# A change to a kernel

A Trainium2 kernel in Tile. Each change is traced through the code before it is run; then its result is given, and at the end why.

## The inputs

From the reference program:

~~~python
D_MODEL = 1024
BATCH = 1
SEQ = 1024
DEPTH = 2
N_A_LAYERS = DEPTH // 2
N_B_LAYERS = DEPTH - N_A_LAYERS
HG_HEADS = 8
HG_DIM = D_MODEL // HG_HEADS
HG_CHUNK = 32
SW_Q_HEADS = 16
SW_KV_HEADS = 4
SW_HEAD_DIM = D_MODEL // SW_Q_HEADS
SW_GROUP = SW_Q_HEADS // SW_KV_HEADS
SW_WINDOW = 128
REL_BUCKETS = 32
REL_MAX_DIST = 128
FFN_DIM = 2816
CONV_WIDTH = 3
ALPHA = (2.0 * DEPTH) ** 0.25
BETA = (8.0 * DEPTH) ** -0.25
LN_EPS = 1e-5
RMS_EPS = 1e-6
kernel_name = "yoco_hgrn2_swa_sink_convffn"
_drawn_inputs = setup_inputs
def setup_inputs(seed: int = 0) -> dict:
    key = jax.random.key(seed)
    ks = jax.random.split(key, 24)
    D, F = D_MODEL, FFN_DIM
    kv_dim = SW_KV_HEADS * SW_HEAD_DIM
    nrm = jax.random.normal
    x = nrm(ks[0], (BATCH, SEQ, D), jnp.float32)
    hgrn_w_in = nrm(ks[1], (N_A_LAYERS, D, 4 * D), jnp.float32) * D ** -0.5
    hgrn_w_in = hgrn_w_in.at[..., 2 * D:3 * D].multiply(BETA)
    hgrn_lb_logits = nrm(ks[2], (N_A_LAYERS + 1, D), jnp.float32) * 0.5
    hgrn_gnorm_w = 1.0 + 0.02 * nrm(ks[3], (N_A_LAYERS, HG_DIM), jnp.float32)
    hgrn_w_out = nrm(ks[4], (N_A_LAYERS, D, D), jnp.float32) * D ** -0.5 * BETA
    swa_w_q = nrm(ks[5], (N_B_LAYERS, D, D), jnp.float32) * D ** -0.5
    swa_sinks = nrm(ks[6], (N_B_LAYERS, SW_Q_HEADS), jnp.float32) * 0.5
    swa_w_out = nrm(ks[7], (N_B_LAYERS, D, D), jnp.float32) * D ** -0.5 * BETA
    shared_w_kv = nrm(ks[8], (D, 2 * kv_dim), jnp.float32) * D ** -0.5
    shared_w_kv = shared_w_kv.at[:, kv_dim:].multiply(BETA)
    rel_bias = nrm(ks[9], (REL_BUCKETS, SW_Q_HEADS), jnp.float32) * 0.5
    ffn_w_in = nrm(ks[10], (DEPTH, D, 2 * F), jnp.float32) * D ** -0.5 * BETA
    ffn_conv_w = nrm(ks[11], (DEPTH, CONV_WIDTH, 2 * F), jnp.float32) * CONV_WIDTH ** -0.5
    ffn_conv_b = nrm(ks[12], (DEPTH, 2 * F), jnp.float32) * 0.02
    ffn_w_out = nrm(ks[13], (DEPTH, F, D), jnp.float32) * F ** -0.5 * BETA
    ln_mix_g = 1.0 + 0.02 * nrm(ks[14], (DEPTH, D), jnp.float32)
    ln_mix_b = 0.02 * nrm(ks[15], (DEPTH, D), jnp.float32)
    ln_ffn_g = 1.0 + 0.02 * nrm(ks[16], (DEPTH, D), jnp.float32)
    ln_ffn_b = 0.02 * nrm(ks[17], (DEPTH, D), jnp.float32)
    return {"x": x, "hgrn_w_in": hgrn_w_in, "hgrn_lb_logits": hgrn_lb_logits,
            "hgrn_gnorm_w": hgrn_gnorm_w, "hgrn_w_out": hgrn_w_out,
            "swa_w_q": swa_w_q, "swa_sinks": swa_sinks, "swa_w_out": swa_w_out,
            "shared_w_kv": shared_w_kv, "rel_bias": rel_bias,
            "ffn_w_in": ffn_w_in, "ffn_conv_w": ffn_conv_w, "ffn_conv_b": ffn_conv_b,
            "ffn_w_out": ffn_w_out, "ln_mix_g": ln_mix_g, "ln_mix_b": ln_mix_b,
            "ln_ffn_g": ln_ffn_g, "ln_ffn_b": ln_ffn_b}
def setup_inputs(seed=0):
    import zlib
    import numpy as np
    out = dict(_drawn_inputs(seed))
    spreads = {}
    factors = {'hgrn_lb_logits': 4.483,
     'hgrn_gnorm_w': 25.717,
     'swa_sinks': 37.944,
     'rel_bias': 4.733,
     'ffn_conv_b': 8.0}
    for name, (base, spread) in spreads.items():
        noise = np.random.default_rng([zlib.crc32(name.encode()), seed]).standard_normal(out[name].shape)
        drawn = base * np.exp(spread * noise) if base else spread * noise
        out[name] = __import__('jax').numpy.asarray(drawn.astype(out[name].dtype))
    for name, factor in factors.items():
        out[name] = (out[name] * factor).astype(out[name].dtype)
    return out
~~~

## The kernel

This version passes the check below. Parts that the changes do not touch are left out, as marked.

~~~python
from contextlib import ExitStack, nullcontext
import numpy as np
import concourse.bass as bass
import concourse.tile as tile
from concourse import mybir
from concourse._compat import with_exitstack
from concourse.masks import make_identity
F32 = mybir.dt.float32
F32R = mybir.dt.float32r
U8 = mybir.dt.uint8
AF = mybir.ActivationFunctionType
ALU = mybir.AluOpType
P = 128
S = 1024
D = 1024
NB = S // P
KC = D // P
BL = 32
NH = 8
FF = 2816
NF = FF // P
ALPHA = float(4.0 ** 0.25)
LN_EPS = 1e-5
RMS_EPS = 1e-6
NEG = -3.0e38
BUCKETS = (list(range(16)) + [16] * 3 + [17] * 2 + [18] * 3 + [19] * 3 + [20] * 4 + [21] * 4
# ... lines 27 to 43 left out
class Order:
    def __init__(self):
        self.t = 0.0
        self.chains = []
    def spawn(self, gen, delay=0.0):
        task = [self.t + delay, gen]
        self.chains.append(task)
        return task
    def step(self, task):
        try:
            wait = next(task[1])
            task[0] = self.t + wait
        except StopIteration:
            task[1] = None
            self.chains.remove(task)
    def tick(self):
        for task in sorted(self.chains, key=lambda k: k[0]):
            if task[0] <= self.t:
                self.step(task)
    def finish(self, tasks):
        for task in tasks:
            while task[1] is not None:
                self.step(task)
@with_exitstack
def trunk(ctx: ExitStack, tc: tile.TileContext, a: dict, out: bass.AP):
    nc = tc.nc
    PS = bass.MemoryType.PSUM
    od = Order()
    EN = mybir.EngineType
    cp = ctx.enter_context(tc.tile_pool(name="cp", bufs=1))
    sm = ctx.enter_context(tc.tile_pool(name="sm", bufs=2))
    rp = ctx.enter_context(tc.tile_pool(name="rp", bufs=1))
    mmp = ctx.enter_context(tc.tile_pool(name="mmp", bufs=4, space=PS))
    axp = ctx.enter_context(tc.tile_pool(name="axp", bufs=2, space=PS))
    drp = ctx.enter_context(tc.tile_pool(name="drp", bufs=1, space=bass.MemoryType.DRAM))
    cp.tile([P, 224], F32, name="pad0")
    T = cp.tile([P, 2, KC, S], F32R, name="T")
    HL = cp.tile([P, 12 * 1024], F32R, name="HL")
    ident = cp.tile([P, P], F32, name="ident")
    nhalf = cp.tile([P, 1], F32, name="nhalf")
    par = cp.tile([P, 81], F32, name="par")
    cwt = cp.tile([P, 2, 4, 2 * NF], F32, name="cwt")
    lbt = cp.tile([P, 2, NH], F32, name="lbt")
    msk = cp.tile([P, 7 * BL + P], U8, name="msk")
    cp.tile([P, 120], F32, name="pad1")
    h2d = drp.tile([P, 8, D], F32, name="h2d")
    ynd = drp.tile([P, 8, D], F32, name="ynd")
    gd = drp.tile([P, NF, S], F32, name="gd")
    rbd = drp.tile([16, 2 * P], F32, name="rbd")
    lmd = drp.tile([2, 2, D], F32, name="lmd")
    bsd = [drp.tile([P, FF // 256, 2, D], F32, name=f"bsd{l}") for l in range(2)]
    def psmm():
        return mmp.tile([P, 512], F32, name="psmm")
    def psax():
        return axp.tile([P, 1024], F32, name="psax")
    def urgent():
        return tc.high_priority(offset=300)
    ring = {"hl": 4, "raw": 0}
    tail = {}
    raw_tiles = [rp.tile([P, 1024], F32, name=f"raw{i}") for i in range(3)]
    def hl_at(i):
        return HL[:, 2048 * i:2048 * (i + 1)].rearrange("p (h n) -> p h n", h=2)
    def hl_slot(j):
        return hl_at(j // 2)[:, j % 2, :]
    def load(loads):
        raw = raw_tiles[ring["raw"] % 3]
        ring["raw"] += 1
        for view, src in loads(raw):
            nc.sync.dma_start(view, src)
        return raw
    def low_part(lo, src, hi, eng):
        make = lambda e: e.tensor_tensor(lo, src, hi.bitcast(F32), op=ALU.subtract)
        if isinstance(eng, list):
            eng.append(lambda: make(nc.vector))
        else:
            return make(eng or nc.vector)
    def split_into(hl, raw, eng=None):
        nc.scalar.copy(hl[:, 0], raw)
        low_part(hl[:, 1], raw, hl[:, 0], eng)
        return hl
    def split_raw(raw, eng=None):
        ring["hl"] += 1
        return split_into(hl_at((ring["hl"] - 1) % 6), raw, eng)
    def unit(loads, eng=None):
        return split_raw(load(loads), eng)
    def col_unit(w, c0, eng=None):
        wv = w.rearrange("(kc p) c -> p kc c", p=P)
        hl = unit(lambda r: [(r.rearrange("p (k c) -> p k c", k=KC), wv[:, :, c0:c0 + P])], eng)
        return hl.rearrange("p h (k c) -> p h k c", k=KC)
    def mm3(ps, st, mv, start, stop, n=512, group=True):
        free = dict(skip_group_check=not group)
        nc.tensor.matmul(ps, st(0), mv(0), start=start, stop=False, **free)
        nc.tensor.matmul(ps, st(0), mv(1), start=False, stop=False, **free)
        nc.tensor.matmul(ps, st(1), mv(0), start=False, stop=stop, **free)
        od.t += 3 * n / 2365.0
    def mm32(ps, lhsT, rhs, start=True, stop=True, cost=0.218, **kw):
        nc.tensor.matmul(ps, lhsT, rhs, start=start, stop=stop, **kw)
        od.t += cost
    def tr(ps, src):
        nc.tensor.transpose(ps, src, ident)
        od.t += 0.109
    def proj_T(hl, half, ps):
        for kc in range(KC):
            mm3(ps, lambda i: hl[:, i, kc, :], lambda i: T[:, i, kc, half * 512:(half + 1) * 512],
                kc == 0, kc == KC - 1)
            od.tick()
    def proj_tok(us, tp, ps):
        for i in range(2):
            for kc in range(KC):
                mm3(ps[:, i * 256:(i + 1) * 256], lambda j: T[:, j, kc, (2 * tp + i) * P:(2 * tp + i + 1) * P],
                    lambda j: us[kc // 4][:, j, kc % 4, :], kc == 0, kc == KC - 1, n=256)
                od.tick()
    def split(hi, lo, src, eng=None):
        nc.scalar.copy(hi, src)
        return low_part(lo, src, hi, eng)
    def split_scaled(hi, lo, src, scale):
        nc.scalar.activation(hi, src, AF.Copy, scale=scale)
        nc.vector.scalar_tensor_tensor(lo, src, scale, hi.bitcast(F32), op0=ALU.mult, op1=ALU.subtract)
    half_stats = {}
    def ln_half(tb, i):
        if tb not in half_stats:
            half_stats[tb] = sm.tile([P, 2, 6], F32, name="st", bufs=8)
        nc.vector.bn_stats(half_stats[tb][:, i, :], Y[:, tb, i * 512:(i + 1) * 512])
    def ln_stats(tb):
        st = half_stats.pop(tb)
        mv = sm.tile([P, 2], F32, name="mv")
        rs = sm.tile([P, 1], F32, name="rs")
        nc.vector.bn_aggr(mv, st)
        nc.vector.tensor_scalar(rs, mv[:, 1:2], 1.0, LN_EPS, op0=ALU.mult, op1=ALU.add)
        nc.gpsimd.tensor_tensor(rs, rs, nhalf, op=ALU.pow)
        return mv, rs
    def ln_mid(tb):
        yield 11.0 if tb < 4 else 18.0
        ps = psax()
        for kc in range(KC):
            tr(ps[:, kc * P:(kc + 1) * P], Y[:, tb, kc * P:(kc + 1) * P])
        ts = slice(tb * P, (tb + 1) * P)
        split(T[:, 0, :, ts], T[:, 1, :, ts], ps.rearrange("p (k t) -> p k t", k=KC))
    def ln_by_rows(tb, rows, dst, n=1):
        y = Y[:, tb, :]
        mv, rs = ln_stats(tb)
        parts = [slice(h * D // n, (h + 1) * D // n) for h in range(n)]
        for hs in parts:
            nc.vector.scalar_tensor_tensor(y[:, hs], y[:, hs], mv[:, 0:1], rows[0][:, hs],
                                           op0=ALU.subtract, op1=ALU.mult)
        for hs in parts:
            made = nc.vector.scalar_tensor_tensor(y[:, hs], y[:, hs], rs, rows[1][:, hs], op0=ALU.mult, op1=ALU.add)
            nc.sync.dma_start(dst[:, hs], y[:, hs])
        return made
    def row_tiles(tiles, g, b):
        for r, v in zip(tiles, (g, b)):
            nc.sync.dma_start(r, bass.AP(tensor=v.tensor, offset=v.offset, ap=[[0, P], [1, D]]))
        return tiles
    def Y_to_T(h0, h1, t0, t1, eng=None):
        ts = slice(t0 * P, t1 * P)
        split(T[:, 0, h0:h1, ts], T[:, 1, h0:h1, ts], Y[:, h0:h1, ts], eng)
    def out_loads(rows, dh, kcs):
        return lambda r: [(r.rearrange("p (k c) -> p k c", c=512)[p0:p0 + n, i, :], src[:, dh * 512:(dh + 1) * 512])
                          for i, kc in enumerate(kcs) for p0, n, src in rows(kc)]
    def out_unit(rows, u, eng=None):
        hl = unit(out_loads(rows, 0, (2 * u, 2 * u + 1)), eng)
        return [hl[:, :, :512], hl[:, :, 512:]]
    def late_load(rows, u):
        return load(out_loads(rows, 1, (2 * u, 2 * u + 1)))
    def late_begin(rows):
        first = ring["raw"]
        return [raw_tiles[(first + i) % 3] for i in range(3)], [late_load(rows, u) for u in range(3)]
    def out_late(us, raw, u, TX):
        place = TX[u // 2].rearrange("p h k n -> p (h k n)")[:, u % 2 * 2048:(u % 2 + 1) * 2048]
        pair = place.rearrange("p (b h n) -> p h b n", b=2, h=2)
        split(pair[:, 0], pair[:, 1], raw.rearrange("p (b n) -> p b n", b=2))
        for b in range(2):
            us.append(place[:, b * 1024:(b + 1) * 1024].rearrange("p (h n) -> p h n", h=2))
    def out_part(ps, us, tb, kcs, first=0, last=KC - 1):
        for kc in kcs:
            mm3(ps, lambda j: T[:, j, kc, tb * P:(tb + 1) * P], lambda j: us[kc][:, j, :], kc == first, kc == last)
            od.tick()
    def out_proj(us, begun, raws, rows, resid, ff, ln):
        tasks, late = [], []
        for tb in range(NB):
            nc.sync.dma_start(Y[:, tb, :], resid(tb))
        ff.row_loads()
        for tb, ps in enumerate(begun):
            out_part(ps, us, tb, [KC - 1])
        for dh in range(2):
            if dh:
                ff.weights(1)
            for tb in range(NB):
                if dh == 0 and tb < 4:
                    out_late(late, raws[tb], tb, ff.TX)
                    if tb == 0:
                        raws.append(late_load(rows, 3))
                elif dh == 0 and tb == 4:
                    ff.weights(0)
                if dh:
                    tb = (tb + 4) % NB
                if dh == 0 and tb < len(begun):
                    ps = begun[tb]
                else:
                    ps = psmm()
                    out_part(ps, late if dh else us, tb, range(KC))
                y = Y[:, tb, dh * 512:(dh + 1) * 512]
                with urgent() if dh else nullcontext():
                    nc.vector.scalar_tensor_tensor(y, y, ALPHA, ps, op0=ALU.mult, op1=ALU.add)
                    ln_half(tb, dh)
                if dh == 1:
# ... lines 250 to 254 left out
    def piece(j):
        t = hl_slot(j) if j < 12 else tail["R"][:, j - 12, :]
        return t.rearrange("p (h n) -> p h n", h=2)
    class Up:
        def __init__(self, l, pool, rx):
            self.l, self.rx = l, rx
            self.wv = a["ffn_w_in"][l].rearrange("(kc p) c -> p kc c", p=P)
            first = pool.tile([P, 2, 2, 4, 512], F32R, name="TX")
            self.pair = first
            self.TX = [first[:, 0], first[:, 1], pool.tile([P, 2, 4, 512], F32R, name="TZ")]
            self.W, self.raw, self.pieces, self.turned = {}, {}, 0, set()
            self.lows, self.ahead, self.sums = [], None, list(range(FF // 128))
        def row_loads(self):
            l = self.l
            self.rows = [tail["R"][:, j, :].bitcast(F32) for j in range(2)]
            for j in range(2):
                nc.sync.dma_start(self.rows[j], bass.AP(tensor=lmd.tensor, offset=lmd.offset + (2 * j + l) * D,
                                                        ap=[[0, P], [1, D]]))
# ... lines 273 to 305 left out
        def weights(self, fc):
            self.weight_load(fc)
            self.weight_sums(fc)
# ... lines 309 to 326 left out
        def weight_sums(self, fc):
            steps = self.weight_steps(fc)
            next(steps)
            if fc:
                for _ in steps:
                    pass
                while self.lows:
                    self.lows.pop(0)()
            else:
                self.last = lambda: next(steps, None)
                next(steps)
                self.lows.pop(0)()
# ... lines 339 to 352 left out
        def quarter(self, rows, q):
            return rows.rearrange("p (b q n) -> p b q n", b=2, q=2)[:, :, q, :]
# ... lines 355 to 368 left out
        def product(self, p, fc, ps, first=True, group=True):
            TX = self.TX
# ... lines 371 to 382 left out
        def chained(self, p, fc, banks):
            A, B, M = [banks.get(i) for i in (1, 2, 5)]
            C = Y[:, 2 * (fc % 2):2 * (fc % 2) + 2, :]
# ... lines 386 to 424 left out
        def begun(self, p, fc, ps, banks):
            C = Y[:, 2 * (fc % 2):2 * (fc % 2) + 2, :]
# ... lines 427 to 438 left out
        def collect(self, p, fc, ps):
            C = Y[:, 2 * (fc % 2):2 * (fc % 2) + 2, :]
# ... lines 441 to 472 left out
        def run(self, ready, down):
# ... lines 474 to 501 left out
            for p, fc in todo:
# ... lines 503 to 509 left out
                if fc < 2:
                    self.collect(p, fc, self.product(p, fc, ax[2 + fc], first=False, group=False))
                elif fc == 2 or fc == 3 and p == 1:
                    own = held[fc].get({6: 1, 7: 1, 4: 1, 3: 5}.get(p, p))
                    self.product(p, fc, own, first=p in (1, 2, 5), group=p == 2)
                    self.begun(p, fc, own, held[fc])
                    if p == 3:
# ... lines 517 to 519 left out
                else:
                    with tc.manual_schedule(engines={EN.PE, EN.Activation, EN.DVE}):
                        self.chained(p, fc, held[fc])
                if fc == NF - 1 and p in (5, 2, 4):
                    down.ahead.append(down.operands(0, len(down.ahead)))
            for _ in self.second:
                pass
    class Down:
        H = NF // 2
        ORDER = [1, 2, 5, 6, 7, 3, 4]
        def __init__(self, l, raw):
            self.last = l == 1
            self.w, self.sums, self.tasks, self.ahead = a["ffn_w_out"][l], bsd[l], [], []
            self.raw = list(raw)
        def begin(self, pool, banks, after):
            self.after = after
            self.banks = banks
            self.R = pool.tile([P, 2, self.H, 512], F32, name="R")
            n = len(self.ahead) % 3
            self.raw = self.raw[:3 - n] + [pool.tile([P, 1024], F32, name="rd")] + self.raw[3 - n:]
        def block_a(self, dst, k, ar, ac):
            nc.sync.dma_start(dst, gd[:, ac * self.H + k, ar * 512:(ar + 1) * 512])
        def block_b(self, dst, k, br, bc):
            f0 = (br * self.H + k) * P
            nc.sync.dma_start(dst, self.w[f0:f0 + P, bc * 512:(bc + 1) * 512])
        def sum_b(self, dst, k, t):
            i, j = {1: (0, 0), 3: (0, 1), 4: (1, 0), 2: (1, 1)}[t]
            nc.sync.dma_start(dst, self.sums[:, k, i, j * 512:(j + 1) * 512])
        def operands(self, i, k):
            p = self.ORDER[i]
            R = self.R[:, :, k, :] if i > 1 else None
            x = self.raw[0].rearrange("p (b n) -> p b n", b=2)
            self.raw = self.raw[1:] + self.raw[:1]
            if p == 1:
                self.block_a(x[:, 0], k, 0, 0)
                self.block_b(x[:, 1], k, 0, 0)
            elif p == 2:
                self.block_a(x[:, 0], k, 0, 1)
                self.block_b(x[:, 1], k, 1, 0)
            elif p == 5:
                self.block_a(R[:, 0], k, 1, 0)
                self.block_a(x[:, 0], k, 1, 1)
                self.sum_b(R[:, 1], k, 1)
                tt(R[:, 0], R[:, 0], x[:, 0], op=add)
                x = R
            elif p == 6:
                self.block_a(x[:, 0], k, 0, 0)
                self.sum_b(R[:, 1], k, 2)
                tt(R[:, 0], R[:, 0], x[:, 0], op=sub)
                x = R
            elif p == 7:
                self.block_a(x[:, 0], k, 1, 1)
                self.sum_b(x[:, 1], k, 3)
                tt(x[:, 0], x[:, 0], R[:, 0], op=sub)
            elif p == 3:
                self.block_a(x[:, 0], k, 0, 1)
                self.block_b(x[:, 1], k, 1, 1)
                tt(x[:, 0], x[:, 0], R[:, 0], op=sub)
            else:
                self.block_a(x[:, 0], k, 1, 1)
                self.sum_b(x[:, 1], k, 4)
            slots = {3: [10, 11, 12, 13, 14, 2, 7, 8, 9, 0, 1], 4: [6, 3, 4, 5, 2, 0, 1, 6, 3, 4, 5]}
            j = slots[p][k] if p in slots and not self.last else (i * self.H + k) % 15
            j = (j + 4) % 7 if j < 7 else j
            if j < 6:
                hl = hl_at(j)
            elif j == 6:
                hl = tail["R"][:, :2, :]
            else:
                hl = T[:, (j - 7) // 4, (j - 7) % 4 * 2:(j - 7) % 4 * 2 + 2, :]
            hl = hl.rearrange("p h (b n) -> p h b n", b=2)
            split(hl[:, 0], hl[:, 1], x)
            return hl
        def evacuate(self, p, tb, ps, ln):
            lo, hi = [Y[:, t, :].rearrange("p (h n) -> p h n", h=2) for t in (tb, tb + 4)]
            both = ps.unsqueeze(1).to_broadcast([P, 2, 512])
            with urgent():
                if p == 1:
                    for y in (lo, hi):
                        nc.vector.scalar_tensor_tensor(y, y, ALPHA, both, op0=ALU.mult, op1=ALU.add)
                elif p in (6, 7):
                    tt(hi, hi, both, op=add)
# ... lines 602 to 604 left out
                ln_half(tb if p in (2, 3) else tb + 4, 0 if p in (2, 4) else 1)
            if p in (3, 4):
                task = ln(tb if p == 3 else tb + 4, self)
                if task is not None:
                    self.tasks.append(od.spawn(task))
        def product(self, i, ln):
            p, H = self.ORDER[i], self.H
            banks = self.banks[i % 2]
            hls, late = dict(enumerate(self.ahead)) if i == 0 else {}, H - (4 if p == 4 or self.last and p == 3 else 5)
            if self.last and p == 4:
                late = 0
            held = []
            steps = [(k, tb) for k in range(late) for tb in range(4)]
            for k, tb in steps + [(k, tb) for tb in range(4) for k in range(late, H)]:
                if k not in hls:
                    hls[k] = self.operands(i, k)
                hl = hls[k]
                mm3(banks[tb], lambda j: hl[:, j, 0, tb * P:(tb + 1) * P], lambda j: hl[:, j, 1, :],
                    k == 0, k == H - 1)
                od.tick()
                if k == H - 1:
                    if i < 2:
                        self.later.append(lambda p=p, tb=tb: self.evacuate(p, tb, banks[tb], ln))
                    elif i == 3 or self.last and p == 3:
                        held.append(tb)
                        if tb > 1:
                            self.evacuate(p, held.pop(0), banks[tb - 2], ln)
                    else:
                        self.evacuate(p, tb, banks[tb], ln)
                yield
            for tb in held:
                self.evacuate(p, tb, banks[tb], ln)
        def run(self, end_rows, ln):
            def row_load(tb):
                with tc.issue_after(self.after.ins):
                    nc.sync.dma_start(Y[:, tb, :], ynd[:, tb, :])
            self.later = [lambda tb=tb: row_load(tb) for tb in (0, 4, 1, 5, 2, 6, 3, 7)]
            for i in range(7):
                for n, _ in enumerate(self.product(i, ln)):
                    if n % 4 == 3 and 44 * i + n > 8 and self.later:
                        self.later.pop(0)()
                    if i == 5 and n == 20:
                        row_tiles([self.free_rows(j) for j in range(2)], *end_rows)
            return self.tasks
        def free_rows(self, j):
            return self.R[:, 0, 2 * j:2 * j + 2, :].rearrange("p a n -> p (a n)")
    x = a["x"][0]
    w_in = a["hgrn_w_in"][0]
    w_iv = w_in.rearrange("(kc p) c -> p kc c", p=P)
    hod = drp.tile([P, 6, S], F32, name="hod")
    ctx.enter_context(tc.tile_pool(name="rpad", bufs=1, side="right")).tile([P, 8], F32, name="rpad")
    with tc.tile_pool(name="hp", bufs=1, reuse_waits="tile") as hp:
        def v_load(h, u):
            return load(lambda r: [(r.rearrange("p (k c) -> p k c", k=4),
                                    w_iv[:, 4 * u:4 * u + 4, 2 * D + h * P:2 * D + (h + 2) * P])])
        def one_load(h, g):
            c0 = g * D + h * P
            return load(lambda r: [(r.rearrange("p (k c) -> p k c", k=KC), w_iv[:, :, c0:c0 + P])])
        VT, GT = {}, {}
        state = {"first": -1, "turned": -1, "summed": -1, "wide": -1, "done": -1, "values": 1, "projected": -1}
        def v_block(us, tp):
            if tp == 0:
                VT[0] = hp.tile([P, 2, NB, P], F32, name="V")
            ps = psmm()
            proj_tok(us, tp, ps)
            return nc.scalar.copy(VT[0][:, :, 2 * tp:2 * tp + 2].rearrange("p e t c -> p t e c"),
                                  ps.rearrange("p (t e c) -> p t e c", t=2, e=2))
        nc.gpsimd.memset(nhalf, -0.5)
        make_identity(nc, ident)
        one = hp.tile([P, P], F32, name="one")
        nc.gpsimd.memset(one, 1.0)
        A = hp.tile([P, NB, P], F32, name="A")
        nc.gpsimd.memset(A, 0.0)
        Ab = hp.tile([P, NB, BL], F32, name="Ab")
        nc.gpsimd.memset(Ab, 0.0)
        xpool = ExitStack()
        X = xpool.enter_context(tc.tile_pool(name="xp", bufs=1, side="right", reuse_waits="tile")).tile(
            [P, NB, D], F32, name="X")
        XF = {tb: hp.tile([P, S], F32, name=n) for tb, n in enumerate(("kp", "og", "gt1", "gt2", "qp", "tot", "St", "kd"))}
        with tc.tile_pool(name="ep", bufs=1, reuse_waits="tile") as ep:
            pr = ep.tile([81, P], F32, name="pr")
            turned_x = {}
            def x_load(tb):
                nc.sync.dma_start(X[:, tb, :], x[tb * P:(tb + 1) * P, :])
            def x_block(tb):
                ps = psax()
                for kc in range(KC):
                    tr(ps[:, kc * P:(kc + 1) * P], X[:, tb, kc * P:(kc + 1) * P])
                ts, part = slice(tb * P, (tb + 1) * P), ps.rearrange("p (k t) -> p k t", k=KC)
                cast = nc.scalar.copy(T[:, 0, :, ts], part)
                turned_x[tb] = cast, low_part(T[:, 1, :, ts], part, T[:, 0, :, ts], None)
# ... lines 696 to 705 left out
            def x_copy(tb):
                nc.vector.tensor_copy(XF[tb], copies[tb])
            def x_single(tb):
                yield 0.0
                x_block(tb)
            def x_pair(tb):
                yield 0.0
                x_block(tb)
                yield 0.5
                x_block(tb + 1)
            warm = sm.tile([P, 1], F32, name="warm")
            mf = hp.tile([P, 7 * BL + P], F32, name="fg")
            with tc.manual_schedule(engines={EN.PE, EN.SP, EN.Activation, EN.DVE}):
# ... lines 719 to 721 left out
                for i, n in enumerate(("ln_mix_g", "ln_mix_b")):
                    nc.gpsimd.dma_start(lmd[i], a[n])
                nc.scalar.copy(warm, nhalf)
                x_load(0)
# ... lines 726 to 734 left out
                for j in range(2):
                    low_part(hl[:, 1, j * 512:(j + 1) * 512], raw0[:, j * 512:(j + 1) * 512],
                             hl[:, 0, j * 512:(j + 1) * 512], nc.gpsimd)
                us = [hl.rearrange("p h (k c) -> p h k c", k=4)]
                x_block(0)
# ... lines 740 to 759 left out
            ps = psmm()
            nc.tensor.transpose(ps[:, :81], pr, ident[:81, :81])
            nc.vector.tensor_copy(par, ps[:, :81])
            lm = ep.tile([P, NH], F32, name="lm")
            le = ep.tile([P, 2, NH], F32, name="le")
# ... lines 765 to 779 left out
        def conv_params():
            yield 290.0
            crs = []
            for l in range(2):
                for k in range(2):
                    cr = hp.tile([88, P], F32, name="cr", bufs=4)
# ... lines 786 to 790 left out
            rb = hp.tile([32, 16], F32, name="rb")
            nc.sync.dma_start(rb, a["rel_bias"])
            oh = hp.tile([32, 2 * P], F32, name="oh")
# ... lines 794 to 800 left out
            rl = hp.tile([16, 2 * P], F32, name="oh")
# ... lines 802 to 806 left out
        SX = {}
        for p in (3, 6):
            SX[p] = pools[p].enter_context(tc.tile_pool(name=f"sx{p}", bufs=1, side="right", reuse_waits="tile")).tile(
# ... lines 810 to 812 left out
        for tb in range(4):
# ... lines 814 to 824 left out
        N = len(pairs)
# ... lines 826 to 836 left out
        def columns(n):
            kind, h = pairs[n]
            if kind == "fq":
                return D + h * P, h * P
            g = 3 if kind == "g" else 2
            return g * D + h * P, g * D + (h + 1) * P
        def two(t):
            return t.rearrange("p (b n) -> p b n", b=2)
        def half_load(dst, c0):
            for r in range(2):
                nc.sync.dma_start(dst[:, r].rearrange("p (k c) -> p k c", k=4), w_iv[:, 4 * r:4 * r + 4, c0:c0 + P])
        def load_first(n):
            i = rot["r"]
            rot["r"] = (i + 2) % 3
            pieces[n] = [two(raw_tiles[(i + j) % 3]) for j in range(3)]
            firsts[n] = raw_tiles[i]
            half_load(pieces[n][0], columns(n)[0] if n < N else 3 * D + 7 * P)
        def load_second(n):
            half_load(pieces[n][1], columns(n)[1])
        def split_two(n, p, q, src):
            i, j = place[n, p], place[n, q]
            if i > j:
                i, j, src = j, i, src[:, ::-1]
            split(ring8[:, i:j + 1:j - i, 0], ring8[:, i:j + 1:j - i, 1], src)
        def split_one(n, p, src):
            s = place[n, p]
            split(ring8[:, s, 0], ring8[:, s, 1], src)
        def first_split(n):
            split_two(n, 1, 2, pieces[n][0])
        def sums_first(n):
            r1, r2, e = pieces[n]
            tt(r1[:, 0], r2[:, 0], r1[:, 0], op=sub)
            tt(e[:, 1], r2[:, 1], r1[:, 0], op=sub)
            tt(e[:, 0], r2[:, 1], r2[:, 0], op=sub)
        def sums_second(n):
            r1, r2, e = pieces[n]
            tt(r1[:, 1], r1[:, 1], e[:, 1], op=sub)
        def third_split(n):
            split_two(n, 7, 6, pieces[n][2])
        def second_split(n):
            split_two(n, 5, 4, pieces[n][0])
        def last_split(n):
            split_one(n, 3, pieces[n][1][:, 1])
        def single_weights():
            r, e = pieces[N][0], pieces[N][2]
            tt(e[:, 0], r[:, 1], r[:, 0], op=sub)
            split_two(N, 1, 2, r)
            split_one(N, 0, e[:, 0])
        jobs = {}
        def job(key, *fs):
            jobs.setdefault(key, []).extend(fs)
# ... lines 888 to 899 left out
        def do(key):
            for f in jobs.pop(key, []):
                f()
        bank = {}
        def forget(D0, ts, ps, h):
            nc.scalar.activation(D0[:, ts], ps, AF.Tanh, scale=0.5)
            nc.scalar.activation(D0[:, ts], D0[:, ts], AF.Identity, bias=lbt[:, 0, h:h + 1], scale=lbt[:, 1, h:h + 1])
            nc.scalar.activation(state["kp"][:, ts], D0[:, ts], AF.Identity, bias=one[:, 0:1], scale=-1.0)
        dest = {}
        H0, H1 = slice(0, 512), slice(512, 1024)
        def product(n, p):
            kind, h = pairs[n]
            if p == 1:
                bank[n] = {1: psmm()}
                if kind == "fq":
                    assert state["first"] >= h - 1
                    dest[n] = hp.tile([P, S], F32, name="fg"), hp.tile([P, S], F32, name="qs")
                elif kind == "g":
                    dest[n] = [hp.tile([P, S], F32, name=f"gt{(h + i) % 3}") for i in range(2)]
                    GT[h], GT[h + 1] = dest[n]
                else:
                    VT[h // 2] = hp.tile([P, 2, NB, P], F32, name="V")
# ... lines 922 to 930 left out
            for k in range(4):
                mm3(ps, lambda j: ring8[:, s, j, k * P:(k + 1) * P], lambda j: moving(j, k),
                    p in (1, 2, 5) and k == 0, k == 3, group=p == 2)
                od.tick()
            D0, D1 = dest[n]
            M = bank[n].get(5)
            with urgent():
# ... lines 938 to 950 left out
                elif p == 2:
                    tt(D0[:, H0], D0[:, H0], ps, op=add)
                    if kind == "fq":
                        while state["turned"] < h - 1:
                            od.step(chain)
                        state["kp"] = hp.tile([P, S], F32, name="kp")
# ... lines 957 to 974 left out
        def turn_values(h):
            for e in range(2):
                yield (0.5, 1.5)[e]
                v = VT[h // 2][:, e]
                ps = psax()
                for c in range(NB):
                    tr(ps[:, c * P:(c + 1) * P], v[:, c, :])
                with urgent():
                    nc.scalar.copy(v, ps.rearrange("p (c t) -> p c t", c=NB))
                yield 1.5
                state["values"] = h + e
        weights = {"out": {}}
        def recur(h, qs, fg, kp):
            SP = {0: (7.5, 4.4, 4.4, 2.8, 2.8, 3.2, 8.0), NH - 1: (7.0, 4.2, 4.2, 2.4, 2.6, 2.6, 8.0)}.get(
                h, (7.0, 5.0, 5.0, 2.8, 2.8, 3.2, 8.0))
            qp = hp.tile([P, S], F32, name="qp")
            tot = hp.tile([P, S], F32, name="tot")
            def column_sums(ps, r, n):
                rv = r.rearrange("p (c b t) -> p c b t", b=P // BL, t=n)
                for b in range(P // BL):
                    mm32(ps[b * BL:(b + 1) * BL], one[:, :BL], rv[:, :, b, :], cost=ps.shape[1] / 2400.0,
                         tile_position=(0, b * BL))
            def place(dst, mi, src, view=lambda t: t):
                mask = view(msk[:, mi * BL:(mi + 1) * BL])
                return nc.vector.copy_predicated(dst, mask.unsqueeze(1).to_broadcast(list(dst.shape)), src)
            def scores(pv, q, k):
                for c in range(NB):
                    for b in range(P // BL):
                        o, bs = b * BL, slice(c * P + b * BL, c * P + (b + 1) * BL)
                        mm32(pv[o:o + BL, c, :], k[:, bs], q[:, bs], cost=0.03, tile_position=(0, o))
            def wide_scores(ps, m, q, k):
                for c in range(NB):
                    for b in range(P // (2 * m)):
                        t = c * P + 2 * m * b + m
                        for o in range(2 * m * b, 2 * m * b + m, BL):
                            mm32(ps[o:o + BL, t:t + m], k[:, c * P + o:c * P + o + BL], q[:, t:t + m],
                                 cost=0.03 * m / BL, tile_position=(0, o))
            def put(ps, m):
                pv = ps.rearrange("p (c t) -> p c t", c=NB)
                for b in range(P // (2 * m)):
                    o = 2 * m * b
                    nc.scalar.copy(A[o:o + m, :, o + m:o + 2 * m], pv[o:o + m, :, o + m:o + 2 * m])
            level = [qp, kp, fg, 0]
            kept = []
            def again():
                if h < NH - 1:
                    return psax()
                if not kept:
                    kept.append(psax())
                return kept[0]
            def update(i, into=None):
                m = 1 << i
                nb = S // (2 * m)
                q, k, Tm, off = level
                nq, nk = into or (q, k)
                view = lambda t, u: t.rearrange("p (b u m) -> p b u m", u=2, m=m)[:, :, u, :]
                tv = Tm[:, off:off + 2 * nb].rearrange("p (b u) -> p b u", u=2)
                with urgent() if i else nullcontext():
                    newest[0] = nc.vector.tensor_tensor(view(nq, 1), view(q, 1),
                                                        tv[:, :, 0:1].to_broadcast([P, nb, m]), op=ALU.mult)
                    (nc.gpsimd if 0 < i and h < NH - 1 else nc.vector).tensor_tensor(view(nk, 0), view(k, 0),
                                                                  tv[:, :, 1:2].to_broadcast([P, nb, m]), op=ALU.mult)
                    if into:
                        nc.scalar.copy(view(nq, 0), view(q, 0))
                        nc.scalar.copy(view(nk, 1), view(k, 1))
                noff = 0 if i == 0 else off + 2 * nb
                last = nc.vector.tensor_tensor(tot[:, noff:noff + nb], tv[:, :, 0], tv[:, :, 1], op=ALU.mult)
                level[:] = nq, nk, tot, noff
                return last
            yield 0.0
            with urgent() if h == 0 else nullcontext():
                r0 = hp.tile([P, S], F32, name="St")
                nc.vector.tensor_tensor(r0, qs, kp, op=ALU.mult)
                nc.vector.tensor_tensor(qp, qs, fg, op=ALU.mult)
                r1 = hp.tile([P, S // 2], F32, name="kd")
                nc.vector.tensor_tensor(r1, kp[:, 0::2], qp[:, 1::2], op=ALU.mult)
                update(0)
                r2 = hp.tile([P, 2, S // 4, 2], F32, name="og" if h < NH - 1 else "gt2")
                for j in range(2):
                    nc.vector.tensor_tensor(r2[:, j], kp[:, j::4].unsqueeze(2).to_broadcast([P, S // 4, 2]),
                                            qp.rearrange("p (b u) -> p b u", u=4)[:, :, 2:], op=ALU.mult)
                update(1)
            state["first"] = h
            yield SP[0]
            ps = psax()
# ... lines 1060 to 1073 left out
            q2, k2 = hp.tile([P, S], F32, name="St"), hp.tile([P, S], F32, name="kd")
# ... lines 1075 to 1083 left out
            for b in range(P // BL):
                bs = slice(b * BL, (b + 1) * BL)
                nc.scalar.copy(A[bs, :, bs], Ab[bs])
            yield SP[2]
            pss = psax(), psax()
            wide_scores(pss[0], 32, q2, k2)
            wide_scores(pss[1], 64, qp, kp)
            update(6)
            for ps, m in zip(pss, (32, 64)):
                put(ps, m)
            state["wide"] = h
# ... lines 1095 to 1097 left out
            for c in range(NB):
                cs = slice(c * P, (c + 1) * P)
                tr(ps[:, cs], kp[:, cs])
            kd = hp.tile([P, S], F32, name="kd")
# ... lines 1102 to 1107 left out
            V = VT[h // 2][:, h % 2]
            ps = again()
            for c in range(NB - 1):
                cs = slice(c * P, (c + 1) * P)
                mm32(ps[:, cs], kd[:, cs], V[:, c, :])
            St = hp.tile([P, NB, P], F32, name="St")
            with urgent():
                nc.vector.tensor_copy(St[:, 1, :], ps[:, :P])
                for c in range(1, NB - 1):
                    nc.vector.scalar_tensor_tensor(St[:, c + 1, :], St[:, c, :], tot[:, off + c:off + c + 1],
                                                   ps[:, c * P:(c + 1) * P], op0=ALU.mult, op1=ALU.add)
            yield SP[5]
            ps = again()
            for c in range(NB):
                cs = slice(c * P, (c + 1) * P)
                mm32(ps[:, cs], A[:, c, :], V[:, c, :], stop=c == 0)
                if c:
                    mm32(ps[:, cs], qp[:, cs], St[:, c, :], start=False)
            og = hp.tile([P, NB, P], F32, name="og")
            ss = sm.tile([P, NB], F32, name="ss")
            pv = ps.rearrange("p (c t) -> p c t", c=NB)
            for c in range(NB):
                nc.scalar.activation(og[:, c, :], pv[:, c, :], AF.Square, accum_out=ss[:, c:c + 1])
            nc.gpsimd.tensor_scalar(ss, ss, 1.0 / P, RMS_EPS, op0=ALU.mult, op1=ALU.add)
            nc.gpsimd.tensor_tensor(ss, ss, nhalf.to_broadcast([P, NB]), op=ALU.pow)
            nc.vector.tensor_tensor(og, pv, ss.unsqueeze(2).to_broadcast([P, NB, P]), op=ALU.mult)
            state["summed"] = h
            yield SP[6]
# ... lines 1136 to 1138 left out
            gated = lambda dst, ts: nc.vector.scalar_tensor_tensor(dst, ps[:, ts], par[:, 80:81], GT[h][:, ts],
                                                                   op0=ALU.mult, op1=ALU.mult)
            if h < NH - 1:
                gated(GT[h], slice(0, S))
                if h < NH - 2:
                    yield 1.5
                    nc.sync.dma_start(hod[:, h, :], GT[h])
# ... lines 1146 to 1154 left out
        def out_split(raw, u):
            hl = split_into(hl_at(u), raw)
            out_us.extend([hl[:, :, :512], hl[:, :, 512:]])
        tasks = {}
        def every_head():
            for h in range(NH):
# ... lines 1161 to 1163 left out
                for wait in task:
                    while h == NH - 2 and state["summed"] == h and wait > 0 and not tasks:
                        if state["projected"] > h:
                            tasks[h + 1] = recur(h + 1, *weights["out"].pop(h + 1))
# ... lines 1168 to 1174 left out
        def begin(kind, half):
            ts = (H0, H1)[half]
            ps = psmm()
            proj_T(w0[kind], half, ps)
            if kind == "f":
                forget(first[0], ts, ps, 0)
            else:
                nc.scalar.activation(first["fqg".index(kind)][:, ts], ps, AF.Silu)
        with tc.manual_schedule(engines={EN.PE, EN.SP}):
            first = [hp.tile([P, S], F32, name=n) for n in ("fg", "qs", "gt0")]
            state["kp"] = hp.tile([P, S], F32, name="kp")
# ... lines 1186 to 1210 left out
            for n, p in seq[:-3]:
# ... lines 1212 to 1218 left out
                elif (n, p) == (N - 1, 6):
                    pools[6].close()
                    again = tc.tile_pool(name="ra", bufs=1, side="right", reuse_waits="tile")
                    RA = pools[6].enter_context(again).tile([P, 4, S], F32, name="RA")
# ... lines 1223 to 1228 left out
            def back(half, hs):
                ts = slice(512 * half, 512 * half + 512)
                for h in hs:
                    n = 2 if h < 4 else 1
                    src = RA[:, h:h + n, ts] if h < 4 else heads[h - 4][:, ts].unsqueeze(1)
                    split(T[:, 0, h:h + n, ts], T[:, 1, h:h + n, ts], src)
            GT[NH - 1] = hp.tile([P, S], F32, name="gt1")
# ... lines 1236 to 1249 left out
            heads = [hp.tile([P, S], F32, name=n) for n in ("fg", "qs")]
# ... lines 1251 to 1256 left out
        late = late_begin(rows1)
# ... lines 1258 to 1267 left out
        for tb in range(4, 6):
# ... lines 1269 to 1273 left out
    Y = ctx.enter_context(tc.tile_pool(name="yp", bufs=1, side="right", reuse_waits="tile")).tile(
        [P, 8, D], F32, name="Y")
    def ffn(l, begun, us, late, rows, resid, end_rows, ln):
        with tc.tile_pool(name=f"t{l}", bufs=1, reuse_waits="tile") as pool:
            tail["R"] = pool.tile([P, 3, 1024], F32R, name="HT")
            raws, parts = late
            down = Down(l, raws)
            with tc.tile_pool(name=f"u{l}", bufs=1, reuse_waits="tile") as pu:
                up = Up(l, pu, raws)
                lns = out_proj(us, begun, parts, rows, resid, up, up.ln)
                up.run(lns, down)
            with tc.tile_pool(name=f"d{l}", bufs=1, reuse_waits="tile") as pd:
                down.begin(pd, up.pairs, up.stored)
                return down.run(end_rows, ln)
    def ln_next(tb, down):
        ln_by_rows(tb, [down.free_rows(j) for j in range(2)], h2d[:, tb, :])
        return ln_mid(tb)
    lns = ffn(0, begun, us, late, rows1, lambda tb: x[tb * P:(tb + 1) * P, :],
              (a["ln_ffn_g"][0], a["ln_ffn_b"][0]), ln_next)
    with tc.tile_pool(name="at", bufs=1, reuse_waits="tile") as at:
        K = at.tile([P, 2, 2, S], F32R, name="K")
        tri = at.tile([P, P], F32, name="tri")
        nc.scalar.dma_start(tri, a["tri"])
        sk = at.tile([P, 16], F32, name="sk")
        nc.scalar.dma_start(sk, bass.AP(tensor=a["swa_sinks"].tensor, offset=0, ap=[[0, P], [1, 16]]))
        at.tile([P, 112], F32, name="pad")
        wkv = a["shared_w_kv"]
        wkvv = wkv.rearrange("(kc p) c -> p kc c", p=P)
        Vt = at.tile([P, NB, 256], F32, name="Vt")
        Vd = at.tile([P, NB - 1, 256], F32, name="Vd")
# ... lines 1304 to 1312 left out
        def k_part(half):
            ts = slice(half * 512, (half + 1) * 512)
            for c in range(2):
                ps = psmm()
                proj_T(khl[c], half, ps)
                split(K[:, 0, c, ts], K[:, 1, c, ts], ps)
        def v_part(tp):
            ps = psmm()
            proj_tok(uv, tp, ps)
            nc.scalar.copy(Vt[:, 2 * tp:2 * tp + 2, :], ps.rearrange("p (a b) -> p a b", a=2))
            j0 = max(2 * tp, 1)
            nc.gpsimd.tensor_tensor(Vd[:, j0 - 1:2 * tp + 1, :], Vt[:, j0:2 * tp + 2, :], Vt[:, j0 - 1:2 * tp + 1, :],
                                    op=ALU.subtract)
        wq = a["swa_w_q"][0].rearrange("(kc p) (h e) -> p kc h e", p=P, e=64)
        W0 = at.tile([P, 2, 4, P], F32, name="W0")
        bfs = {}
        def bias_load(c):
            pp, r = divmod(c, 4)
            bfs[c] = at.tile([P, 2, P], F32, name="bf", bufs=3)
            nc.sync.dma_start(bfs[c], bass.AP(tensor=rbd.tensor, offset=rbd.offset + (8 * pp + r) * 2 * P,
                                              ap=[[1, P], [8 * P, 2], [1, P]]))
        lows = []
        def q_unit(c):
            bias_load(c)
            pp, r = divmod(c, 4)
            ring["hl"] = (2, 3, 4, 5, 0, 1, 4, 5)[c]
            hl = unit(lambda t: [(t.rearrange("p (k g e) -> p k g e", k=KC, g=2)[:, :, g, :],
                                  wq[:, :, 8 * pp + 4 * g + r, :]) for g in range(2)], lows)
            return hl.rearrange("p h (k c) -> p h k c", k=KC)
        def q_proj(hl):
            qs, done = [], []
            yield qs, done
            for half in range(2):
                q = at.tile([P, 2, 512], F32R, name="q", bufs=3)
# ... lines 1347 to 1356 left out
        def q_split(q, ps):
            split_scaled(q[:, 0], q[:, 1], ps, 0.125)
        outs = {}
        def attend(c, bp, q):
# ... lines 1361 to 1373 left out
            XS = at.tile([P, 2, 2, 144], F32, name="X", bufs=4)
            X, XS = XS[:, :, :, :P], XS[:, :, :, :P + 1]
# ... lines 1376 to 1388 left out
            nm = sm.tile([P, 2, 2], F32, name="nm")
            dn = sm.tile([P, 2, 2], F32, name="dn")
# ... lines 1391 to 1403 left out
            W = W0 if bp % 2 else Y[:, NB - 1, :].rearrange("p (k g s) -> p k g s", k=2, g=4)
# ... lines 1405 to 1430 left out
        def rows2(k):
            pp, r = divmod(k, 4)
            return [(64 * e, 64, wo2[(8 * pp + 4 * e + r) * 64:(8 * pp + 4 * e + r + 1) * 64, :]) for e in range(2)]
# ... lines 1434 to 1453 left out
        def make_lows():
            while lows:
                lows.pop(0)()
        flight = []
        with tc.manual_schedule(engines={EN.PE, EN.Activation, EN.DVE, EN.Pool}):
# ... lines 1459 to 1475 left out
            nc.scalar.activation(sm.tile([P, 1], F32, name="warm"), nhalf, AF.Exp)
# ... lines 1477 to 1552 left out
    def ln_end(tb, down):
        ln_by_rows(tb, [down.free_rows(j) for j in range(2)], out[0, tb * P:(tb + 1) * P, :], 2 if tb == NB - 1 else 1)
    ffn(1, begun, us, late, rows2, lambda tb: h2d[:, tb, :], (a["ln_ffn_g"][1], a["ln_ffn_b"][1]), ln_end)
_INS = ["x", "hgrn_w_in", "hgrn_lb_logits", "hgrn_gnorm_w", "hgrn_w_out", "swa_w_q", "swa_sinks", "swa_w_out",
        "shared_w_kv", "rel_bias", "ffn_w_in", "ffn_conv_w", "ffn_conv_b", "ffn_w_out",
        "ln_mix_g", "ln_mix_b", "ln_ffn_g", "ln_ffn_b"]
def build(arrays):
    import concourse.bacc as bacc
    nc = bacc.Bacc("TRN2", target_bir_lowering=False, num_devices=1, dynamic_dma_scratch_size=1024)
    aps = {n: nc.dram_tensor(f"in_{n}_dram", v.shape, mybir.dt.from_np(v.dtype), kind="ExternalInput").ap()
           for n, v in arrays.items()}
    out = nc.dram_tensor("out_0_dram", (1, S, D), F32, kind="ExternalOutput").ap()
    with tile.TileContext(nc) as tc, tc.manual_schedule(engines={mybir.EngineType.PE}):
        trunk(tc, aps, out)
    return nc
def kernel(**inputs):
    from concourse.bass_utils import run_bass_kernel_spmd
    arrays = {n: np.ascontiguousarray(inputs[n]) for n in _INS}
    arrays.update(constant_arrays())
    nc = build(arrays)
    r = run_bass_kernel_spmd(nc, [{f"in_{n}_dram": v for n, v in arrays.items()}], core_ids=[0])
    return r.results[0]["out_0_dram"]
~~~

## The check

Each version is built for the chip and then run in the instruction-level simulator with its race detector on. The run must end, and the outputs must be finite and agree with the reference within bounds. A version can fail by a data race, a semaphore race, a deadlock, NaN or inf, wrong values, a read of memory that it has not written, or a refusal by the build. The simulator fills memory that was never written with NaN and refuses most reads of bytes that still belong to an earlier tile. Tile gives a tile its slot at its first write; tiles of one tag take their slots in the order in which the code first writes them, while other ready work may be reordered; a deadlock over slots is found when the kernel is built.

## Change 1, to the kernel above

~~~diff
--- before.py
+++ after.py
@@ -136,6 +136,17 @@
         nc.tensor.matmul(ps, st(0), mv(1), start=False, stop=False, **free)
         nc.tensor.matmul(ps, st(1), mv(0), start=False, stop=stop, **free)
         od.t += 3 * n / 2365.0
+    def mm3_rows(pss, st, mv, start, stop):
+        first = [start, start]
+        halves = [slice(0, 64), slice(64, 128)]
+        for t in range(2):
+            for i, j in ((0, 0), (0, 1), (1, 0)):
+                for g in range(2):
+                    u = g ^ t
+                    nc.tensor.matmul(pss[u], st(u, i)[halves[g]], mv(j)[halves[g]], start=first[u],
+                                     stop=stop and t == 1 and i == 1, skip_group_check=True)
+                    first[u] = False
+        od.t += 6 * 512 / 2390.0
     def mm32(ps, lhsT, rhs, start=True, stop=True, cost=0.218, **kw):
         nc.tensor.matmul(ps, lhsT, rhs, start=start, stop=stop, **kw)
         od.t += cost
@@ -614,13 +625,16 @@
             if self.last and p == 4:
                 late = 0
             held = []
-            steps = [(k, tb) for k in range(late) for tb in range(4)]
-            for k, tb in steps + [(k, tb) for tb in range(4) for k in range(late, H)]:
+            steps = [(k, t2) for k in range(late) for t2 in (0, 2)]
+            for k, t2, e in [(k, t2, e) for k, t2 in steps + [(k, t2) for t2 in (0, 2) for k in range(late, H)]
+                             for e in range(2)]:
+                tb = t2 + e
                 if k not in hls:
                     hls[k] = self.operands(i, k)
                 hl = hls[k]
-                mm3(banks[tb], lambda j: hl[:, j, 0, tb * P:(tb + 1) * P], lambda j: hl[:, j, 1, :],
-                    k == 0, k == H - 1)
+                if e == 0:
+                    mm3_rows(banks[t2:t2 + 2], lambda u, j: hl[:, j, 0, (t2 + u) * P:(t2 + u + 1) * P],
+                             lambda j: hl[:, j, 1, :], k == 0, k == H - 1)
                 od.tick()
                 if k == H - 1:
                     if i < 2:
~~~

### Trace

1. The diff, hunk by hunk.
- Hunk 1 adds `mm3_rows`: twelve matmuls per call into two PSUM banks `pss[0]`, `pss[1]`. Operands are cut to partitions 0:64 or 64:128, with `skip_group_check=True`, and `od.t` is advanced. No pool, tag or semaphore is added.
- Hunk 2, in `Down.product`: the step list goes by pairs `t2` in (0, 2) with `e` in (0, 1). One `mm3_rows` on `banks[t2:t2 + 2]` replaces two `mm3` calls. The evacuation order for the late `k` changes with it.

2. One call by hand, with `u = g ^ t`. Bank index and row half for each matmul:
- t=0: (0,0): g=0 → bank 0, rows 0:64; g=1 → bank 1, rows 64:128. The same pair follows for (0,1) and (1,0). These are matmuls 1 to 6.
- t=1: g=0 → bank 1, rows 0:64; g=1 → bank 0, rows 64:128, three times. These are matmuls 7 to 12.
- Bank 0 is written by 1, 3, 5 (low rows) and 8, 10, 12 (high rows). Bank 1 is written by 2, 4, 6 (high rows) and 7, 9, 11 (low rows).

3. Is the arithmetic the same? Each bank receives hi·hi, hi·lo and lo·hi over both contraction halves. That is the sum `mm3` formed over 128 partitions. `st(u, i)` is `hl[:, j, 0, (t2 + u) * P:(t2 + u + 1) * P]`, so for t2=2, u=1 it covers columns 384:512 of a 512-wide half, which is in bounds. The bank is `banks[t2 + u]`, the one the old code used for that `tb`. The values agree as long as the writes land cleanly.

4. Do the flags hold? `first = [start, start]`, so at k=0 matmul 1 opens bank 0 and matmul 2 opens bank 1, and `first[u] = False` follows each. Both write M=128 columns, so all four quadrants are cleared and then overwritten, and every later matmul adds. `stop and t == 1 and i == 1` marks only the (1,0) pair of t=1: matmuls 11 (bank 1) and 12 (bank 0), the last write to each. The flags are right.

5. Are the operands legal? The stationary operand is [64, 128] and the moving operand is [64, 512], both float32r, both starting at partition 0 or both at 64. The output is a full [128, 512] fp32 bank starting at partition 0. The row position must match the operands' start partition and be one of 0/32/64/96, and 0 and 64 qualify. No `tile_position` is passed, unlike `column_sums`. The printed lines do not show how the builder derives it, so a refusal there cannot be traced. Slicing `banks[t2:t2 + 2]` depends on `up.pairs`, which is set in the left-out part of `run`.

6. What the halves do on the array. Partitions 0:64 and 64:128 select two different row tiles. The Trainium skill, "TensorE: Matmul & The Clock Gate", states that matmuls in distinct row groups run concurrently, starting about 4 ns apart, while start and end stay in program order. Inside t=0 the neighbours 1 and 2 overlap in time, one in bank 0 and one in bank 1. Different banks, no conflict. Matmuls 1, 3, 5 use the same row tile and the same bank, so they follow one another through that tile.

7. The turn from t=0 to t=1. Matmul 6 is g=1, u=1: rows 64:128 into `pss[1]`. Matmul 7 is g=0, `u = 0 ^ 1 = 1`: rows 0:64 into `pss[1]`. They are direct neighbours in the PE queue, in different row tiles, writing the same bank on all 128 partitions and all 512 columns. Does anything keep 7 from starting while 6 streams?
- Program order orders the starts and the ends. By step 6 it does not make 7 start after 6 has ended. Matmul 7 waits only for its own tile, which matmul 5 frees about when 6 is still finishing.
- The Trainium skill, "PSUM — Partial Sum Buffer", states that different row tiles may not access one bank at the same time and that software must synchronise them. It reports error 1004 for such writes at four or more fp32 columns.
- `mm3_rows` holds no wait, drain or manual dependency between the `t` trips. Tile gives two TensorE instructions queue order only. `skip_group_check=True` concerns the accumulation group, not timing.
- Bank 0 has the same gap: matmul 5 (low rows) and matmul 8 (high rows) have no semaphore between them.

Nothing closes this. Two row tiles write one bank × quadrant with no ordering.

8. Where it is first met. Layer 0, i=0, p=1: H=11, `late = 11 - 5 = 6`. The first step is k=0, t2=0, e=0, and matmuls 6 and 7 of that call already form the pair on `banks[1]`. It recurs in each of the 22 calls per product. For late k the same pair of banks runs back to back: matmul 12 of k=6 (bank 0, high rows) is followed by matmul 1 of k=7 (bank 0, low rows), which is a second adjacent conflict.

9. The step count. The old list had 4·6 + 4·5 = 44 yields. The new one has (2·6 + 2·5)·2 = 44, which matches `44 * i + n` in `run`. The `self.later` pops and `n == 20` fall on the same counts.

10. Evacuation order. At k=10 the order is (t2=0, e=0) tb 0, then tb 1, then after k=6..10 of t2=2, tb 2 and tb 3. Both banks are complete before either `evacuate` is traced, since the matmuls go out at e=0. For the `held` branch: held=[0], then [0,1]; tb=2 pops 0 with `banks[0]`, tb=3 pops 1 with `banks[1]`, and the final loop takes 2 and 3. The order is as before. If two of the banks are halves of one `psax` tile, the DVE read touches a different 2 KiB bank from the PE writes in flight. The body of `evacuate` is partly left out.

11. Operand slots. `operands(i, k)` is still called once per k, in rising k. In the old order the tb=0 evacuation, and with it `ln`, came right after `operands(i, 10)`. It still comes after that call. With `late = 0` (last layer, p=4) all eleven `hl` are made during t2=0 and read again in t2=2, in slots (66+k) % 15, which are eleven distinct slots. No slot is overwritten earlier than before.

12. Weighing. Values, flags, counts and slots hold. The one fault traced is the unsynchronised pair of row tiles on one PSUM bank, present on every schedule from the first call of `Down.product`. A build refusal over the missing `tile_position` or the half-partition float32r operands would come earlier, but no printed line shows it. The forecast is a PSUM bank conflict, reported as a data race at matmuls 6 and 7 on `banks[1]`.

Verdict before the run: it fails with a data race (chance of passing: 14 in 100).

### Result

The version failed with a data race.

~~~text
PsumBankConflict: PSUM bank conflict (core 0): PE WRITE(psmm_5337) and the earlier PE WRITE(psmm_5337) both use PSUM bank 2, partitions 0-31, and nothing orders them: the earlier instruction is PE instruction #5348 and engine PE is only synchronized with PE instructions through #5306. PSUM collision: two Tensor Engine matmuls from different row tiles (stationary operands at SBUF partitions 64 and 0, tiling mode 64x128) write the same PSUM bank quadrant (partitions 0-127 and 0-127) without ordering. The PE array runs different row tiles of one tiling mode concurrently; on trn2 this is NRT error 1004 (PSUM_COLLISION) at 4 or more fp32 columns per matmul and silently wrong sums at 1-2 columns.
Prior Instruction I-8407 :  PE Matmult out=[dt.float32@psmm_5337_set:[[512, 128], [1, 512]]] in=[dt.float32r@HL_76_set+795136:[[12288, 64], [1, 512]], dt.float32r@HL_76_set+795776:[[12288, 64], [1, 128]]] start_tensor_calc=False stop_tensor_calc=False tile_size=(64, 128) tile_position=(64, 0) 
Current Instruction I-8408 :  PE Matmult out=[dt.float32@psmm_5337_set:[[512, 128], [1, 512]]] in=[dt.float32r@HL_76_set+8704:[[12288, 64], [1, 512]], dt.float32r@HL_76_set+8320:[[12288, 64], [1, 128]]] start_tensor_calc=False stop_tensor_calc=False tile_size=(64, 128) tile_position=(0, 0) 
~~~

## Trying a fix

Step 7 found this fault: instruction I-8407 is matmul 6 (partitions 64:128) and I-8408 is matmul 7 (partitions 0:64), both into `pss[1]`, bank 2. The repair tried here orders each change of row half through another engine, and also removes step 8's unordered change of half from one k to the next.

~~~diff
--- before.py
+++ after.py
@@ -137,14 +137,17 @@
         nc.tensor.matmul(ps, st(1), mv(0), start=False, stop=stop, **free)
         od.t += 3 * n / 2365.0
-    def mm3_rows(pss, st, mv, start, stop):
+    def mm3_rows(pss, st, mv, start, turn):
         first = [start, start]
         halves = [slice(0, 64), slice(64, 128)]
-        for t in range(2):
+        for t in (turn, 1 - turn):
             for i, j in ((0, 0), (0, 1), (1, 0)):
                 for g in range(2):
                     u = g ^ t
                     nc.tensor.matmul(pss[u], st(u, i)[halves[g]], mv(j)[halves[g]], start=first[u],
-                                     stop=stop and t == 1 and i == 1, skip_group_check=True)
+                                     stop=i == 1, skip_group_check=True)
                     first[u] = False
+            if t == turn:
+                with urgent():
+                    nc.vector.tensor_copy(sm.tile([P, 1], F32, name="warm"), pss[1 - t][:, :1])
         od.t += 6 * 512 / 2390.0
     def mm32(ps, lhsT, rhs, start=True, stop=True, cost=0.218, **kw):
@@ -635,5 +638,5 @@
                 if e == 0:
                     mm3_rows(banks[t2:t2 + 2], lambda u, j: hl[:, j, 0, (t2 + u) * P:(t2 + u + 1) * P],
-                             lambda j: hl[:, j, 1, :], k == 0, k == H - 1)
+                             lambda j: hl[:, j, 1, :], k == 0, k % 2)
                 od.tick()
                 if k == H - 1:
~~~

The copy waits for matmul 6, and matmul 7 overwrites what the copy read, so it must wait for the copy; matmul 8 follows in the queue. Starting odd k with the half in which the even k ended removes the change between calls. Each stretch ends with `stop`, and the next adds with `start=False`, as the kernel already does elsewhere. The copy reuses the tag `warm`, so no space is added. A complaint about reading a partial sum is the main risk left. Chance of passing: 82 in 100.

The patched version passed the check.

The patched version passed the check; it was not run on a chip. The pass shows that the simulator took the copy from `pss[1 - t]` in mid-sum and that the bounds held. The patch cures the fault and keeps both row tiles. It gives up overlap where the halves change, since the Tensor Engine waits for the Vector Engine once in each call. The alternation by `k % 2` was not run alone, so its need is not proven. Ordering through another engine is also one repair, not the only possible one: giving each row half a PSUM bank of its own and adding the two sums afterwards would leave no bank written from two row tiles. That was not tried here.

## Why change 1 failed

The rule is the one step 7 takes from the Trainium skill, "PSUM — Partial Sum Buffer": different row tiles may not write one bank at once, and software must synchronise them. With 512 columns a chip would report error 1004, so the harm is real. Before the change `mm3` gave every matmul all 128 partitions, which is one row tile, so queue order sufficed.

The trace in hindsight. Step 7 decided it, and the result bore it out. One clause of step 1 is false as worded: the evacuations still go in the order tb 0 to 3, as step 10 shows, and only their place among the matmuls moves. The result settles the doubts of step 5, which rested on unprinted builder behaviour and on `up.pairs` in left-out lines: the build accepted the half-partition float32r operands and the slice, and derived `tile_position=(64, 0)` and `(0, 0)`. Step 10 rested partly on the left-out body of `evacuate`. The first run stopped at the first conflict, so it neither confirms nor refutes the further ones that the trace expected, matmuls 5 and 8 on bank 0 in step 7 and 12 against 1 in step 8; the patched version orders the first and avoids the second. The message shows start and stop false on matmuls 6 and 7, as step 4 gives. The patched version's outputs agreed within bounds with the same products, which supports step 3; its `stop` flags differ from those of step 4.

To carry over. When a change cuts matmul operands to partition ranges such as 0:64 and 64:128, list bank and row tile for each matmul in issue order, across loop trips and calls. Where two row tiles of one tiling mode write the same quadrant of one bank, those writes need an explicit synchronisation between them, or each row tile needs a bank of its own.
